# MLP up-projection rewritten as a one-level Strassen–Winograd product over pairs of hidden tiles, with activations and the residual kept in DRAM

A Trainium2 kernel in Tile, reviewed for correctness before it was run.

## The reference

~~~python
import math
import jax, jax.numpy as jnp
from jax import lax
import numpy as np
D_MODEL = 1024
BATCH = 1
SEQ = 1024
DEPTH = 1
GRID_W = 64
CTX_LEN = 256
LRU_WIDTH = 1024
LRU_HEADS = 8
LRU_HEAD_DIM = LRU_WIDTH // LRU_HEADS
LRU_C = 8.0
CONV_WIDTH = 4
CONV_PAD_LEFT = 2
CONV_PAD_RIGHT = CONV_WIDTH - 1 - CONV_PAD_LEFT
FOURIER_WIDTH = 512
FOURIER_GROUPS = 4
FOURIER_GROUP_DIM = FOURIER_WIDTH // FOURIER_GROUPS
N_BRANCHES = 2
IN_COLS = 2 * LRU_WIDTH + FOURIER_WIDTH + N_BRANCHES * D_MODEL
D_FF = 4 * D_MODEL
N_MOD = 6
EPS = 1e-6
POS_MAX_PERIOD = 10000.0
kernel_name = "hybrid_rglru_fnet_dit_block"
def rms_norm(x, g):
    xf = x.astype(jnp.float32)
    y = xf * lax.rsqrt(jnp.mean(xf * xf, axis=-1, keepdims=True) + EPS)
    return (y * g.astype(jnp.float32)).astype(x.dtype)
def modulate(h, shift, scale):
    return h * (1 + scale) + shift
def sincos_1d(pos, dim):
    half = dim // 2
    freqs = jnp.exp(-math.log(POS_MAX_PERIOD) * jnp.arange(half, dtype=jnp.float32) / half)
    ang = pos[:, None] * freqs[None, :]
    return jnp.concatenate([jnp.sin(ang), jnp.cos(ang)], axis=-1)
def grid_pos_embed(n_tokens, dtype):
    rows = n_tokens // GRID_W
    er = sincos_1d(jnp.arange(rows, dtype=jnp.float32), D_MODEL // 2)
    ec = sincos_1d(jnp.arange(GRID_W, dtype=jnp.float32), D_MODEL // 2)
    emb = jnp.concatenate([
        jnp.broadcast_to(er[:, None, :], (rows, GRID_W, D_MODEL // 2)),
        jnp.broadcast_to(ec[None, :, :], (rows, GRID_W, D_MODEL // 2)),
    ], axis=-1)
    return emb.reshape(rows * GRID_W, D_MODEL).astype(dtype)
def depthwise_conv(u, w, b):
    t = u.shape[1]
    up = jnp.pad(u, ((0, 0), (CONV_PAD_LEFT, CONV_PAD_RIGHT), (0, 0)))
    y = b
    for k in range(CONV_WIDTH):
        y = y + up[:, k:k + t] * w[k]
    return y
def rglru_coeffs(xc, w_a, b_a, w_x, b_x, lam):
    bsz, t, _ = xc.shape
    xh = xc.reshape(bsz, t, LRU_HEADS, LRU_HEAD_DIM)
    r = jax.nn.sigmoid(jnp.einsum('bthd,nhde->nbthe', xh, w_a).reshape(2, bsz, t, LRU_WIDTH)
                       + b_a[:, None, None, :])
    i = jax.nn.sigmoid(jnp.einsum('bthd,nhde->nbthe', xh, w_x).reshape(2, bsz, t, LRU_WIDTH)
                       + b_x[:, None, None, :])
    log_a = -LRU_C * r.astype(jnp.float32) * jax.nn.softplus(-lam.astype(jnp.float32))[:, None, None, :]
    a = jnp.exp(log_a)
    mult = jnp.sqrt(-jnp.expm1(2.0 * log_a))
    bterm = mult * (i * xc[None]).astype(jnp.float32)
    return a, bterm
def linear_scan(a, b, h0, reverse):
    def combine(l, r):
        a_l, b_l = l
        a_r, b_r = r
        return a_l * a_r, a_r * b_l + b_r
    a_cum, h = lax.associative_scan(combine, (a, b), reverse=reverse, axis=1)
    return h + a_cum * h0[:, None, :]
def bidir_rglru(xc_ctx, xc_lat, w_a, b_a, w_x, b_x, lam):
    a_c, b_c = rglru_coeffs(xc_ctx, w_a, b_a, w_x, b_x, lam)
    zeros = jnp.zeros((xc_ctx.shape[0], LRU_WIDTH), jnp.float32)
    h_cf = linear_scan(a_c[0], b_c[0], zeros, reverse=False)
    h_cb = linear_scan(a_c[1], b_c[1], zeros, reverse=True)
    a_l, b_l = rglru_coeffs(xc_lat, w_a, b_a, w_x, b_x, lam)
    h_lf = linear_scan(a_l[0], b_l[0], h_cf[:, -1], reverse=False)
    h_lb = linear_scan(a_l[1], b_l[1], h_cb[:, 0], reverse=True)
    return h_cf, h_cb, (h_lf + h_lb).astype(xc_lat.dtype)
def fourier_mix(u):
    bsz, t, _ = u.shape
    ug = u.astype(jnp.float32).reshape(bsz, t, FOURIER_GROUPS, FOURIER_GROUP_DIM)
    y = jnp.fft.fft2(ug, axes=(1, 3), norm="ortho").real
    return y.reshape(bsz, t, FOURIER_WIDTH).astype(u.dtype)
def split_in_cols(u):
    ux = u[..., :LRU_WIDTH]
    uy = u[..., LRU_WIDTH:2 * LRU_WIDTH]
    uf = u[..., 2 * LRU_WIDTH:2 * LRU_WIDTH + FOURIER_WIDTH]
    ug = u[..., 2 * LRU_WIDTH + FOURIER_WIDTH:]
    return ux, uy, uf, ug
def branch_merge(y_lru, uy, uf, ug, w_lru_out, w_f_out, w_out):
    y_a = (y_lru * jax.nn.gelu(uy)) @ w_lru_out
    y_b = fourier_mix(uf) @ w_f_out
    g = jax.nn.sigmoid(ug)
    merged = g[..., :D_MODEL] * y_a + g[..., D_MODEL:] * y_b
    return merged @ w_out
def sq_relu_mlp(h, w1, w2):
    return jnp.square(jax.nn.relu(h @ w1)) @ w2
def setup_inputs(seed: int = 0) -> dict:
    key = jax.random.key(seed)
    ks = jax.random.split(key, 24)
    f32 = jnp.float32
    nrm = lambda k, shape, fan_in: jax.random.normal(k, shape, f32) * (fan_in ** -0.5)
    u = jax.random.uniform(ks[12], (DEPTH, 2, LRU_WIDTH), f32, minval=0.9, maxval=0.999)
    s = u ** (1.0 / LRU_C)
    lam = jnp.log(s) - jnp.log1p(-s)
    return {
        "x": jax.random.normal(ks[0], (BATCH, SEQ, D_MODEL), f32),
        "c": jax.random.normal(ks[1], (BATCH, D_MODEL), f32),
        "ctx": jax.random.normal(ks[2], (BATCH, CTX_LEN, D_MODEL), f32),
        "c_ctx": jax.random.normal(ks[3], (D_MODEL,), f32),
        "w_mod": nrm(ks[4], (DEPTH, D_MODEL, N_MOD * D_MODEL), D_MODEL),
        "b_mod": 0.01 * jax.random.normal(ks[5], (DEPTH, N_MOD * D_MODEL), f32),
        "g_mix": 1.0 + 0.05 * jax.random.normal(ks[6], (DEPTH, D_MODEL), f32),
        "w_in": nrm(ks[7], (DEPTH, D_MODEL, IN_COLS), D_MODEL),
        "conv_w": nrm(ks[8], (DEPTH, CONV_WIDTH, LRU_WIDTH), CONV_WIDTH),
        "conv_b": 0.01 * jax.random.normal(ks[9], (DEPTH, LRU_WIDTH), f32),
        "w_a": nrm(ks[10], (DEPTH, 2, LRU_HEADS, LRU_HEAD_DIM, LRU_HEAD_DIM), LRU_HEAD_DIM),
        "b_a": 0.01 * jax.random.normal(ks[11], (DEPTH, 2, LRU_WIDTH), f32),
        "w_x": nrm(ks[13], (DEPTH, 2, LRU_HEADS, LRU_HEAD_DIM, LRU_HEAD_DIM), LRU_HEAD_DIM),
        "b_x": 0.01 * jax.random.normal(ks[14], (DEPTH, 2, LRU_WIDTH), f32),
        "lam": lam,
        "w_lru_out": nrm(ks[15], (DEPTH, LRU_WIDTH, D_MODEL), LRU_WIDTH),
        "w_f_out": nrm(ks[16], (DEPTH, FOURIER_WIDTH, D_MODEL), FOURIER_WIDTH),
        "w_out": nrm(ks[17], (DEPTH, D_MODEL, D_MODEL), D_MODEL),
        "g_mlp": 1.0 + 0.05 * jax.random.normal(ks[18], (DEPTH, D_MODEL), f32),
        "w1": nrm(ks[19], (DEPTH, D_MODEL, D_FF), D_MODEL),
        "w2": nrm(ks[20], (DEPTH, D_FF, D_MODEL), D_FF),
        "g_final": 1.0 + 0.05 * jax.random.normal(ks[21], (D_MODEL,), f32),
    }
def reference(x, c, ctx, c_ctx, w_mod, b_mod, g_mix, w_in, conv_w, conv_b, w_a, b_a, w_x, b_x,
              lam, w_lru_out, w_f_out, w_out, g_mlp, w1, w2, g_final):
    n_lat = x.shape[1]
    x = x + grid_pos_embed(n_lat, x.dtype)[None]
    for i in range(DEPTH):
        last = i == DEPTH - 1
        mod_l = [m[:, None, :] for m in jnp.split(jax.nn.silu(c) @ w_mod[i] + b_mod[i], N_MOD, axis=-1)]
        mod_c = jnp.split(jax.nn.silu(c_ctx) @ w_mod[i] + b_mod[i], N_MOD, axis=-1)
        sh1, sc1, gt1, sh2, sc2, gt2 = mod_l
        sh1c, sc1c, gt1c, sh2c, sc2c, gt2c = mod_c
        h_lat = modulate(rms_norm(x, g_mix[i]), sh1, sc1)
        h_ctx = modulate(rms_norm(ctx, g_mix[i]), sh1c, sc1c)
        ux_l, uy_l, uf_l, ug_l = split_in_cols(h_lat @ w_in[i])
        if last:
            ux_c = h_ctx @ w_in[i][:, :LRU_WIDTH]
        else:
            ux_c, uy_c, uf_c, ug_c = split_in_cols(h_ctx @ w_in[i])
        xc_l = depthwise_conv(ux_l, conv_w[i], conv_b[i])
        xc_c = depthwise_conv(ux_c, conv_w[i], conv_b[i])
        h_cf, h_cb, y_lru_l = bidir_rglru(xc_c, xc_l, w_a[i], b_a[i], w_x[i], b_x[i], lam[i])
        x = x + gt1 * branch_merge(y_lru_l, uy_l, uf_l, ug_l, w_lru_out[i], w_f_out[i], w_out[i])
        x = x + gt2 * sq_relu_mlp(modulate(rms_norm(x, g_mlp[i]), sh2, sc2), w1[i], w2[i])
        if not last:
            y_lru_c = (h_cf + h_cb).astype(ctx.dtype)
            ctx = ctx + gt1c * branch_merge(y_lru_c, uy_c, uf_c, ug_c, w_lru_out[i], w_f_out[i], w_out[i])
            ctx = ctx + gt2c * sq_relu_mlp(modulate(rms_norm(ctx, g_mlp[i]), sh2c, sc2c), w1[i], w2[i])
    return rms_norm(x, g_final)
_drawn_inputs = setup_inputs
def setup_inputs(seed=0):
    import zlib
    import numpy as np
    out = dict(_drawn_inputs(seed))
    spreads = {}
    factors = {'conv_b': 4.135, 'b_a': 55.934, 'b_x': 22.208}
    for name, (base, spread) in spreads.items():
        noise = np.random.default_rng([zlib.crc32(name.encode()), seed]).standard_normal(out[name].shape)
        drawn = base * np.exp(spread * noise) if base else spread * noise
        out[name] = __import__('jax').numpy.asarray(drawn.astype(out[name].dtype))
    for name, factor in factors.items():
        out[name] = (out[name] * factor).astype(out[name].dtype)
    return out
~~~

## The kernel before

This version passed the check below.

Parts that the change does not touch are left out, as marked.

~~~python
import math
from contextlib import ExitStack, contextmanager
import numpy as np
import concourse.bass as bass
import concourse.tile as tile
from concourse import mybir
from concourse._compat import with_exitstack
from concourse.masks import make_identity
F32 = mybir.dt.float32
F32R = mybir.dt.float32r
BF16 = mybir.dt.bfloat16
I32 = mybir.dt.int32
AF = mybir.ActivationFunctionType
ALU = mybir.AluOpType
P = 128
D = 1024
T = 1024
TC = 256
TL = T + TC
KT = 8
FF = 4096
HB = 512
NK = 258
PAGE = 1032
EPS = 1e-6
PRIO = 600
GC0 = math.sqrt(2.0 / math.pi)
GC1 = GC0 * 0.044715
V_C, V_CC, V_GMIX, V_GMLP, V_CW, V_CB, V_BA, V_BX, V_LAM = 0, 8, 16, 24, 32, 64, 72, 88, 104
V_SH1, V_SC1, V_SH2, V_SC2 = 120, 128, 136, 144
NV = 152
WIN_UY, WIN_UF, WIN_GA, WIN_GB = 8, 16, 20, 28
# ... lines 33 to 35 left out
def block_kernel(es: ExitStack, tc: tile.TileContext, a, out):
    nc = tc.nc
    V, S, PE = nc.vector, nc.scalar, nc.tensor
    dma = nc.sync.dma_start
    const = es.enter_context(tc.tile_pool(name="const", bufs=1))
    wp = es.enter_context(tc.tile_pool(name="wp", bufs=4))
    sm = es.enter_context(tc.tile_pool(name="sm", bufs=4))
    pg = es.enter_context(tc.tile_pool(name="pg", bufs=24))
    psum = es.enter_context(tc.tile_pool(name="psum", bufs=3, space=bass.MemoryType.PSUM))
    dram = es.enter_context(tc.tile_pool(name="dram", bufs=1, space=bass.MemoryType.DRAM))
    uid = [0]
    def nm(s):
        uid[0] += 1
        return f"{s}_{uid[0]}"
    def page(shape, dt=F32, pool=None, tag="s"):
        return (pool or pg).tile(shape, dt, tag=tag, name=nm("pg"))
    def mm_ps():
        return psum.tile([P, 1024], F32, tag="mm", name=nm("mm"))
    def sm_ps():
        return psum.tile([P, HB], F32, tag="sm", name=nm("smp"), bufs=2)
    def wr_tile():
        return wp.tile([P, 1024], F32, tag="wr", name=nm("wr"))
    def tiny(w, dt=F32):
        return sm.tile([P, 32], dt, tag="tiny", name=nm("tiny"), bufs=12)[:, 0:w]
    def split(src, hi, lo):
        return S.activation(hi, src, AF.Copy), V.tensor_tensor(lo, src, f32(hi), ALU.subtract)
    @contextmanager
    def after(*ops):
        with ExitStack() as st:
            for o in ops:
                st.enter_context(tc.issue_after(o.ins))
            yield
    class Stream:
        def __init__(self, items):
            self.items, self.raw, self.done, self.i = items, [], [], 0
        def take(self, prio=PRIO):
            if prio is not None:
                with tc.high_priority(offset=prio):
                    self.ahead()
            w = self.done[self.i]
            self.done[self.i] = None
            self.i += 1
            return w
        def ahead(self, split_to=None, load_to=None):
            while len(self.raw) < min(self.i + 4 if load_to is None else load_to, len(self.items)):
                src, shape = self.items[len(self.raw)]
                r = wr_tile()[:, 0:shape[1] * shape[2]]
                dma(r, src)
                self.raw.append(r)
            while len(self.done) < min(self.i + 3 if split_to is None else split_to, len(self.items)):
                j = len(self.done)
                r, shape = self.raw[j], self.items[j][1]
                h, l = (wp.tile([P, 1024], F32R, tag=t, name=nm(t), bufs=n)[:, 0:shape[1] * shape[2]]
                        for t, n in (("wh", 3), ("wl", 3)))
                if shape[1] == 5:
                    V.tensor_tensor(r[:, 256:512], r[:, 0:256], r[:, 256:512], ALU.add)
                    V.scalar_tensor_tensor(r[:, 0:256], r[:, 0:256], 2.0, r[:, 256:512], ALU.mult, ALU.subtract)
                split(r, h, l)
                self.done.append([t.rearrange("p (a b) -> p a b", b=shape[2]) for t in (h, l)])
    W8 = (P, KT, P)
    order = [(a["win"][WIN_UF + g], W8) for g in range(4)]
    order += [(a["win"][WIN_GA + m], W8) for m in range(KT - 1)]
    order += [(a["win"][0], W8), (a["win"][WIN_GA + KT - 1], W8)]
    for h in range(KT):
        order.append((a["wg"][h], (P, 4, P)))
        if h + 1 < KT:
            order.append((a["win"][h + 1], W8))
        order += [(a["win"][WIN_UY + h], W8), (a["wf"][h], (P, 5, P)), (a["win"][WIN_GB + h], W8)]
    order += [(a["wlo"][m], W8) for m in range(KT)]
    order += [(a["w1"][f], W8) for f in range(FF // P)]
    weights = Stream(order)
    def passes(w, x):
        return ((w[0], x[0]), (w[0], x[1]), (w[1], x[0]))
    ident = const.tile([P, P], F32, name="ident")
    make_identity(nc, ident)
    ones = const.tile([P, 1], F32, name="ones")
    V.memset(ones, 1.0)
    eps = const.tile([P, 1], F32, name="eps")
    V.memset(eps, EPS)
    pv = const.tile([P, NV], F32, name="pv")
    half = const.tile([P, 48], F32, name="half")
    def col(i, t=pv):
        return t[:, i:i + 1]
    def prep_vectors():
        for r0, n in ((0, 120), (120, 32)):
            raw = wr_tile()[:, 0:P]
            dma(raw[0:n], a["vecs"][r0:r0 + n])
            ps = sm_ps()
            PE.transpose(ps[:, 0:n], raw[0:n], ident[0:n, 0:n])
            V.tensor_copy(pv[:, r0:r0 + n], ps[:, 0:n])
        t = tiny(16)
        S.activation(t, pv[:, 0:16], AF.Tanh, scale=0.5)
        V.scalar_tensor_tensor(t, t, 1.0, pv[:, 0:16], ALU.add, ALU.mult)
        V.tensor_scalar(silu, t, 0.5, None, ALU.mult)
        V.tensor_scalar(half[:, 0:32], pv[:, V_BA:V_BA + 32], 0.5, None, ALU.mult)
        t2 = tiny(16)
        V.tensor_scalar(t2[:, 0:8], pv[:, V_SC1:V_SC1 + 8], 1.0, None, ALU.add)
        V.tensor_tensor(gb[:, 0:8], t2[:, 0:8], pv[:, V_GMIX:V_GMIX + 8], ALU.mult)
        V.tensor_scalar(t2[:, 8:16], pv[:, V_SC2:V_SC2 + 8], 1.0, None, ALU.add)
        V.tensor_tensor(gb[:, 8:16], t2[:, 8:16], pv[:, V_GMLP:V_GMLP + 8], ALU.mult)
    silu = const.tile([P, 16], F32, name="silu")
    gb = const.tile([P, 16], F32, name="gb")
    lneg = const.tile([P, 16], F32, name="lneg")
    lhalf = const.tile([P, 16], F32, name="lhalf")
    def prep_lam():
        lam = pv[:, V_LAM:V_LAM + 16]
        ab, z, d, s2, acc = tiny(16), tiny(16), tiny(16), tiny(16), tiny(16)
        V.scalar_tensor_tensor(ab, lam, -1.0, lam, ALU.mult, ALU.max)
        S.activation(z, ab, AF.Exp, scale=-1.0)
        V.tensor_scalar(d, z, 2.0, None, ALU.add)
        V.reciprocal(d, d)
        V.tensor_tensor(z, z, d, ALU.mult)
        V.tensor_tensor(s2, z, z, ALU.mult)
        V.tensor_scalar(acc, s2, 1.0 / 17, 1.0 / 15, ALU.mult, ALU.add)
        for k in (13, 11, 9, 7, 5, 3, 1):
            V.tensor_tensor(acc, acc, s2, ALU.mult)
            V.tensor_scalar(acc, acc, 1.0 / k, None, ALU.add)
        V.tensor_tensor(acc, acc, z, ALU.mult)
        V.tensor_scalar(d, lam, -1.0, 0.0, ALU.mult, ALU.max)
        V.scalar_tensor_tensor(acc, acc, 2.0, d, ALU.mult, ALU.add)
        V.tensor_scalar(lneg, acc, -4.0, None, ALU.mult)
        V.tensor_scalar(lhalf, acc, -2.0, None, ALU.mult)
    def rstd(ss):
        r = tiny(ss.shape[1])
        S.activation(r, ss, AF.Sqrt, scale=1.0 / D, bias=eps)
        V.reciprocal(r, r)
        return r
    def square_sum(src, dst):
        j = sm.tile([P, 1024], BF16, tag="jk", name=nm("jk"), bufs=2)
        S.activation(j[:, 0:src.shape[1]], src, AF.Square, accum_out=dst)
    ga_d = dram.tile([KT, P, T], F32, name="ga_d")
    z_d = dram.tile([KT, P, T], F32, name="z_d")
    gt_d = dram.tile([2, D], F32, name="gt_d")
    gyb_d = dram.tile([KT, P, T], F32, name="gyb_d")
    mod = const.tile([P, 64], F32, name="mod")
    M_SH1, M_GS1, M_SHC, M_GSC, M_SH2, M_GS2 = 0, 8, 16, 24, 32, 40
    gacc, nacc = const.tile([P, D], F32, name="gacc"), [0]
    def gemv_load(kp, new):
        wm = [new([P, 2, 4 * P]) for _ in range(4)]
        for i in range(4):
            dma(wm[i], a["wm0"][kp, :, 2 * i:2 * i + 2, :])
        return wm
    def gemv_acc(wm, which, acc=None, ks=range(KT)):
        if acc is None:
            acc = gacc[:, 4 * P * (nacc[0] % 2):4 * P * (nacc[0] % 2 + 1)]
            nacc[0] += 1
        for k in ks:
            sc = col(8 * which + k, silu)
            w = wm[k // 2][:, k % 2, :]
            if k == 0:
                V.tensor_scalar(acc, w, sc, None, ALU.mult)
            else:
                V.scalar_tensor_tensor(acc, w, sc, acc, ALU.mult, ALU.add)
        return acc
    def gemv_cols(kp, which, acc, ps=None):
        ps = sm_ps() if ps is None else ps
        for j in range(4):
            PE.matmul(ps[:, j:j + 1], acc[:, P * j:P * (j + 1)], ones, start=True, stop=True)
        b, kt = (M_SH1, M_SHC)[which] + 2 * kp, 2 * kp
        d = mod[:, b + 8:b + 10]
        V.tensor_tensor(mod[:, b:b + 2], ps[:, 0:4:2], pv[:, V_SH1 + kt:V_SH1 + kt + 2], ALU.add)
        V.tensor_tensor(d, ps[:, 1:4:2], pv[:, V_GMIX + kt:V_GMIX + kt + 2], ALU.mult)
        V.tensor_tensor(d, d, gb[:, kt:kt + 2], ALU.add)
    class Gemvs:
        def __init__(self):
            self.order, self.k, self.acc = [1, 2, 0, 3], 0, gacc
        def steps(self, n, last=None):
            if self.k == KT:
                self.reduce()
            with after(*([last] if last else [])):
                for k in range(self.k, self.k + n):
                    w = wr_tile()
                    dma(w, a["wm1"][k, :, self.order[0] * D:(self.order[0] + 1) * D])
                    if k == 0:
                        V.tensor_scalar(self.acc, w, col(k, silu), None, ALU.mult)
                    else:
                        V.scalar_tensor_tensor(self.acc, w, col(k, silu), self.acc, ALU.mult, ALU.add)
                    self.k = k + 1
        def reduce(self):
            c0 = self.order.pop(0)
            self.k = 0
            if c0 in (0, 3):
                self.rows(c0 // 3)
            else:
                self.cols(c0)
        def rows(self, i):
            br = wr_tile()
            dma(br[0:1], a["brow"][i:i + 1])
            for h in range(2):
                s = slice(h * HB, (h + 1) * HB)
                ps = sm_ps()
                PE.matmul(ps[0:1], ones, self.acc[:, s], start=True, stop=True)
                V.tensor_tensor(br[0:1, s], br[0:1, s], ps[0:1], ALU.add)
            dma(gt_d[i:i + 1], br[0:1])
        def cols(self, c0):
            ps = sm_ps()
            for k in range(KT):
                PE.matmul(ps[:, k:k + 1], self.acc[:, k * P:(k + 1) * P], ones, start=True, stop=True)
            if c0 == 1:
                V.tensor_tensor(mod[:, M_SH2:M_SH2 + 8], ps[:, 0:8], pv[:, V_SH2:V_SH2 + 8], ALU.add)
            else:
                d = mod[:, M_GS2:M_GS2 + 8]
                V.tensor_tensor(d, ps[:, 0:8], pv[:, V_GMLP:V_GMLP + 8], ALU.mult)
                V.tensor_tensor(d, d, gb[:, 8:16], ALU.add)
    gv = Gemvs()
    hT = [[page([P, T], F32R) for _ in range(2)] for _ in range(KT)]
    hC, ab = [], []
    a64 = const.tile([P, 2, 2, NK], F32R, tag="gt", name="a64")
    def lat_mm(ps, w, k):
        for i, (l, r) in enumerate(passes(w, hT[k])):
            for h in range(2):
                PE.matmul(ps[:, h * HB:(h + 1) * HB], l[:, k, :], r[:, h * HB:(h + 1) * HB],
                          start=k == 0 and i == 0, stop=k == KT - 1 and i == 2)
    def mm_lat(prio=PRIO):
        w = weights.take(prio)
        ps = mm_ps()
        for k in range(KT):
            lat_mm(ps, w, k)
        return ps
    with tc.tile_pool(name="xp", bufs=16, reuse_waits="tile") as xp:
        def xpage(shape, dt=F32):
            return page(shape, dt, xp, "x")
        er, ersel, ec2 = xpage([16, HB]), xpage([16, T]), xpage([P, HB])
        prep_vectors()
        for t, n in ((er, "er"), (ersel, "sel"), (ec2, "ec2")):
            dma(t, a[n])
        ers, selr = xpage([16, 2, HB], F32R), xpage([16, T], F32R)
        V.tensor_copy(selr, ersel)
        split(er, ers[:, 0], ers[:, 1])
        xs, ss, pos = [], tiny(8), []
        for i in range(KT):
            xs.append(xpage([P, D]))
            dma(xs[i], a["x"][i * P:(i + 1) * P])
        wm = [gemv_load(0, page)]
        weights.ahead(0, 3)
        wm.append(gemv_load(1, page))
        for i in range(KT):
            if i < 6:
                if i % 2 == 0:
                    ps = mm_ps()
                pos.append(ps[:, (i % 2) * HB:(i % 2 + 1) * HB])
            else:
                pos.append(sm_ps())
            for j in range(2):
                PE.matmul(pos[i], selr[:, i * P:(i + 1) * P], ers[:, j], start=j == 0, stop=j == 1)
        rs = []
        def add_pos(i):
            V.tensor_tensor(xs[i][:, 0:HB], xs[i][:, 0:HB], pos[i], ALU.add)
            V.tensor_tensor(xs[i][:, HB:D], xs[i][:, HB:D], ec2, ALU.add)
            square_sum(xs[i], ss[:, i:i + 1])
            rs.append(tiny(1))
            S.activation(rs[i], ss[:, i:i + 1], AF.Sqrt, scale=1.0 / D, bias=eps)
        def normalise(i):
            V.reciprocal(rs[i], rs[i])
            if i % 2 == 0 or i == KT - 1:
                S.activation(xs[i], xs[i], AF.Copy, scale=rs[i])
            else:
                V.tensor_scalar(xs[i], xs[i], rs[i], None, ALU.mult)
        def transposed(kt):
            pss = [sm_ps() for _ in range(2)]
            for h in range(2):
                for i in range(4):
                    PE.transpose(pss[h][:, i * P:(i + 1) * P], xs[4 * h + i][:, kt * P:(kt + 1) * P], ident)
            return pss
        def modulate(kt, pss, between=None):
            hf = xpage([P, T])
            for h in range(2):
                s = slice(h * HB, (h + 1) * HB)
                S.activation(hf[:, s], pss[h], AF.Identity, scale=col(M_GS1 + kt, mod), bias=col(M_SH1 + kt, mod))
                if between:
                    split(hf[:, s], *(t[:, s] for t in hT[kt]))
                    between(h)
            if not between:
                split(hf, *hT[kt])
        with tc.manual_schedule(engines={mybir.EngineType.PE, mybir.EngineType.DVE, mybir.EngineType.Activation}):
            S.activation(tiny(1), eps, AF.Sqrt)
            for i in range(KT):
# ... lines 313 to 320 left out
            pt = transposed(0)
            weights.ahead(1, 3)
            weights.ahead(2, 3)
            gemv_cols(0, 0, acc, mm_ps())
            acc = gemv_acc(wm[1], 0, None, (0, 1))
            modulate(0, pt, lambda h: gemv_acc(wm[1], 0, acc, (2,)) if h == 0 else None)
            pt = transposed(1)
            weights.ahead(3, 3)
# ... lines 329 to 361 left out
        dcs = sm.tile([P, 130], F32, tag="dcs", name="dcs", bufs=1)
        dma(dcs, a["dcs"])
        dch = sm.tile([P, 130], F32R, tag="dch", name="dch", bufs=1)
        dcl = sm.tile([P, 130], F32R, tag="dcl", name="dcl", bufs=1)
# ... lines 366 to 373 left out
        e256 = sm.tile([P, 2, 2], F32, tag="e256", name="e256", bufs=1)
        pq = [[page([P, 4, 256], F32R, xp, "x") for _ in range(2)] for _ in range(2)]
        p64 = sm.tile([P, 4, 4], F32, tag="p64", name="p64", bufs=1)
# ... lines 377 to 421 left out
        def ctx_in(kt):
# ... lines 423 to 425 left out
            hf = sm.tile([P, TC], F32, tag="jk", name=nm("hfc"), bufs=2)
# ... lines 427 to 452 left out
        es256 = sm.tile([P, 3], F32, tag="es256", name="es256", bufs=1)
# ... lines 454 to 485 left out
    with tc.tile_pool(name="lp", bufs=14, reuse_waits="tile") as lp:
        def lt(dt=F32, n=TL):
            return lp.tile([P, n], dt, tag="l" if n == TL else "t", name=nm("l"), bufs=12 if n == TL else 2)
# ... lines 489 to 509 left out
        def gates(hd, xc, xh, xl):
# ... lines 511 to 526 left out
            for d in range(2):
# ... lines 528 to 535 left out
                V.scalar_tensor_tensor(ti, ti, 1.0, xc, ALU.add, ALU.mult)
                st.append((tr, ti, q))
            for d in range(2):
                q = st[d][2]
                S.activation(q, q, AF.Sqrt, scale=-0.25)
            for d in range(2):
                tr, ti, q = st[d]
                V.tensor_tensor(ti, ti, q, ALU.mult)
                if d == 0:
                    V.tensor_tensor_scan(q[:, T:TL], tr[:, T:TL], ti[:, T:TL], 0.0, ALU.mult, ALU.add)
                    V.tensor_tensor_scan(q[:, 0:T], tr[:, 0:T], ti[:, 0:T], q[:, TL - 1:TL], ALU.mult, ALU.add)
                else:
                    rv = lambda t, lo, hi: t[:, lo:hi][:, ::-1]
                    V.tensor_tensor_scan(rv(q, T, TL), rv(tr, T, TL), rv(ti, T, TL), 0.0, ALU.mult, ALU.add)
                    V.tensor_tensor_scan(rv(q, 0, T), rv(tr, 0, T), rv(ti, 0, T), q[:, T:T + 1], ALU.mult, ALU.add)
                hs.append(q)
            y = hs[0][:, 0:T]
            return y, V.tensor_tensor(y, y, hs[1][:, 0:T], ALU.add)
        def gelu_out(hd, y):
            ps = mm_lat(PRIO if hd + 1 < KT else None)
            t = lt(n=T)
            S.activation(t, ps, AF.Square, scale=math.sqrt(GC1))
            V.scalar_tensor_tensor(t, t, GC0, ps, ALU.add, ALU.mult)
            S.activation(t, t, AF.Tanh)
            V.scalar_tensor_tensor(t, t, 1.0, ps, ALU.add, ALU.mult)
            V.scalar_tensor_tensor(t, t, 0.5, y, ALU.mult, ALU.mult)
            if hd + 1 < KT:
                dma(z_d[hd], t)
            return t
        def fourier_out(m):
            prio = PRIO if m + 1 < KT else None
            if prio is None:
                with tc.high_priority(offset=PRIO):
                    weights.ahead(weights.i + 2)
            w5 = weights.take(prio)
            uv = []
            for s in range(2):
                ps = mm_ps()
                for par in range(2):
                    o = ps[:, par * HB:par * HB + NK]
                    n = 0
                    for ct in range(2):
                        t = ab[2 * s + ct]
                        w = [x[:, 2 * (1 - s) + ct, :] for x in w5]
                        for l, r in passes(w, (t[:, 0, par, :], t[:, 1, par, :])):
                            PE.matmul(o, l, r, start=n == 0, stop=s == 1 and n == 5)
                            n += 1
                    if s == 0:
                        w = [x[:, 4, :] for x in w5]
                        for i, (l, r) in enumerate(passes(w, (a64[:, 0, par, :], a64[:, 1, par, :]))):
                            PE.matmul(o, l, r, start=False, stop=i == 2)
                uv.append(ps)
            U, W = uv
            yb = lt(n=T)
            lo, hi = (slice(0, 513, 2), slice(1, 512, 2)), (slice(1022, 513, -2), slice(1023, 512, -2))
            ulo, uhi = (slice(0, 257), slice(HB, HB + 256)), (slice(1, 256), slice(HB, HB + 256))
            with tc.high_priority(offset=150):
                for p in range(2):
                    S.activation(yb[:, lo[p]], U[:, ulo[p]], AF.Copy)
                    S.activation(yb[:, hi[p]], U[:, uhi[p]], AF.Copy)
                for p in range(2):
                    V.tensor_tensor(yb[:, lo[p]], yb[:, lo[p]], W[:, ulo[p]], ALU.subtract)
                    V.tensor_tensor(yb[:, hi[p]], yb[:, hi[p]], W[:, uhi[p]], ALU.add)
            g = lt(n=T)
            if prio is None:
                w = weights.take(prio)
                pss = [sm_ps() for _ in range(2)]
                for k in range(KT):
                    for i, (l, r) in enumerate(passes(w, hT[k])):
                        for h in range(2):
                            PE.matmul(pss[h], l[:, k, :], r[:, h * HB:(h + 1) * HB],
                                      start=k == 0 and i == 0, stop=k == KT - 1 and i == 2)
                weights.ahead()
                for h in range(2):
                    S.activation(g[:, h * HB:(h + 1) * HB], pss[h], AF.Tanh, scale=0.5)
            else:
                S.activation(g, mm_lat(prio), AF.Tanh, scale=0.5)
            V.scalar_tensor_tensor(yb, g, 1.0, yb, ALU.add, ALU.mult)
            dma(gyb_d[m], yb)
        def load_z(k):
            hi, lo = page([P, T], F32R), page([P, T], F32R)
            r = wr_tile()
            dma(r, z_d[k])
            split(r, hi, lo)
            return hi, lo
        z = []
        cur = conv(0)
        merge_gate(KT - 1, lambda shape: lt(n=T))
        for hd in range(KT):
            y, last = gates(hd, *cur)
            if hd + 1 < KT:
                cur = conv(hd + 1)
            else:
                z += [load_z(k) for k in range(2)]
            t = gelu_out(hd, y)
            if hd + 1 < KT:
                gv.steps(4, last)
            fourier_out(hd)
        z += [load_z(k) for k in range(2, 4)]
        hi, lo = page([P, T], F32R), page([P, T], F32R)
        split(t, hi, lo)
        zlast = (hi, lo)
    with tc.tile_pool(name="yp", bufs=17, reuse_waits="tile") as yp:
        def ypage(shape, dt=F32):
            return page(shape, dt, yp, "y")
        z += [load_z(k) for k in range(4, KT - 1)]
        z.append(zlast)
        gt = const.tile([P, D], F32, tag="gt", name="gt1")
        dma(gt, gt_d[0].partition_broadcast(P))
        def load_split(src, hi, lo, gate=None):
            r = wr_tile()[:, 0:src.shape[1]]
            dma(r, src)
            if gate is not None:
                V.tensor_tensor(r, r, gate, ALU.mult)
            split(r, hi, lo)
        def load_wo(dh, k):
            s = slice(dh * HB, (dh + 1) * HB)
            t = (page if dh else ypage)([P, 2, HB], F32R)
            load_split(a["w_out"][k * P:(k + 1) * P, s], t[:, 0], t[:, 1])
            return t
        merged, wo = [], [[], []]
        def merge_mm(ps, w, k0, k1):
            for k in range(k0, k1):
                for i, (l, r) in enumerate(passes(w, z[k])):
                    for h in range(2):
                        PE.matmul(ps[:, h * HB:(h + 1) * HB], l[:, k, :], r[:, h * HB:(h + 1) * HB],
                                  start=k == 0 and i == 0, stop=k == KT - 1 and i == 2)
        def merge_out(m, ps):
            gm, gy = (wr_tile() for _ in range(2))
            dma(gm, ga_d[m])
            dma(gy, gyb_d[m])
            V.scalar_tensor_tensor(gm, gm, 1.0, ps, ALU.add, ALU.mult)
            V.tensor_tensor(gy, gy, gm, ALU.add)
            pool = page if m < 4 else ypage
            hi, lo = pool([P, T], F32R), pool([P, T], F32R)
            S.activation(hi, gy, AF.Copy, scale=0.5)
            V.scalar_tensor_tensor(lo, gy, 0.5, f32(hi), ALU.mult, ALU.subtract)
            merged.append((hi, lo))
        pss, ws = [mm_ps() for _ in range(2)], [weights.take() for _ in range(2)]
        for k0, k1 in ((0, 4), (4, 8)):
            for ps, w in zip(pss, ws):
                merge_mm(ps, w, k0, k1)
        for m in range(KT):
            if m >= 2:
                pss.append(mm_ps())
                merge_mm(pss[m], weights.take(), 0, KT)
            merge_out(m, pss[m])
            if m >= 4:
                wo[0] += [load_wo(0, 2 * (m - 4) + k) for k in range(2)]
        x2 = [page([P, D]) for _ in range(KT)]
        h2 = [[None] * KT for _ in range(2)]
        ss2 = tiny(8)
        xn = [None] * KT
        def norm_tile(i):
            square_sum(x2[i], ss2[:, i:i + 1])
            r = rstd(ss2[:, i:i + 1])
            xn[i] = ypage([P, D])
            V.tensor_scalar(xn[i], x2[i], r, None, ALU.mult)
        def norm_half(h):
            for kt in range(KT):
                ps = sm_ps()
                for i in range(4):
                    PE.transpose(ps[:, i * P:(i + 1) * P], xn[4 * h + i][:, kt * P:(kt + 1) * P], ident)
                hf = sm.tile([P, HB], F32, tag="jk", name=nm("hf"), bufs=2)
                if kt % 2:
                    V.tensor_scalar(hf, ps, col(M_GS2 + kt, mod), col(M_SH2 + kt, mod), ALU.mult, ALU.add)
                else:
                    S.activation(hf, ps, AF.Identity, scale=col(M_GS2 + kt, mod), bias=col(M_SH2 + kt, mod))
                t = (page if h else ypage)([P, 2, HB], F32R)
                split(hf, t[:, 0], t[:, 1])
                h2[h][kt] = t
        def out_mm(ps, dh, i, k0, k1):
            for k in range(k0, k1):
                m = [t[:, i * P:(i + 1) * P] for t in merged[k]]
                for j, (l, r) in enumerate(passes(m, (wo[dh][k][:, 0], wo[dh][k][:, 1]))):
                    PE.matmul(ps, l, r, start=k == 0 and j == 0, stop=k == KT - 1 and j == 2)
        for i in range(KT):
            dma(x2[i], a["x"][i * P:(i + 1) * P])
        for dh in range(2):
            s = slice(dh * HB, (dh + 1) * HB)
            pss = []
            def out_ps():
                t = mm_ps()
                pss.extend([t[:, 0:HB], t[:, HB:2 * HB]])
            if dh == 0:
                out_ps()
                for k0, k1 in ((0, 7), (7, 8)):
                    for i in range(2):
                        out_mm(pss[i], dh, i, k0, k1)
            for i in range(KT):
                if i >= len(pss):
                    out_ps()
                if dh or i >= 2:
                    out_mm(pss[i], dh, i, 0, KT)
                g = sm.tile([P, HB], F32, tag="jk", name=nm("g"), bufs=2)
                if dh == 0:
                    pos = page([P, D])
                    dma(pos, a["pos"][i * P:(i + 1) * P])
                    V.tensor_tensor(x2[i], x2[i], pos, ALU.add)
                    if i % 2 == 0:
                        gv.steps(1)
                    if i >= 2:
                        wo[1].append(load_wo(1, i - 2))
                    if i == KT - 1:
                        wo[1] += [load_wo(1, k) for k in (6, 7)]
                with tc.high_priority(offset=150 if dh else 0):
                    V.tensor_tensor(g, pss[i], gt[:, s], ALU.mult)
                    V.tensor_tensor(x2[i][:, s], x2[i][:, s], g, ALU.add)
                if dh == 1:
                    norm_tile(i)
                    if i == 3:
                        norm_half(0)
        gv.reduce()
        norm_half(1)
        gt2 = const.tile([P, D], F32, tag="gt", name="gt2")
        dma(gt2, gt_d[1].partition_broadcast(P))
        def ff1(ps, w, h):
            for k in range(KT):
                for i, (l, r) in enumerate(passes(w, (h2[h][k][:, 0], h2[h][k][:, 1]))):
                    PE.matmul(ps[:, h * HB:(h + 1) * HB], l[:, k, :], r,
                              start=k == 0 and i == 0, stop=k == KT - 1 and i == 2)
        def act(ps):
            r = ypage([P, T])
            S.activation(r, ps, AF.Relu)
            hi, lo = ypage([P, T], F32R), ypage([P, T], F32R)
            S.activation(hi, r, AF.Square)
            V.tensor_tensor(r, r, r, ALU.mult)
            V.tensor_tensor(lo, r, f32(hi), ALU.subtract)
            return hi, lo
        def load_w2(f):
            hi, lo = page([P, D], F32R), page([P, D], F32R)
            load_split(a["w2"][f * P:(f + 1) * P], hi, lo, gt2)
            return hi, lo
        def ff2(ps, i, f0, f1, hs=(0, 1)):
            for f in range(f0, f1):
                l2 = [t[:, i * P:(i + 1) * P] for t in av[f]]
                for j, (l, r) in enumerate(passes(l2, wv[f])):
                    for h in hs:
                        PE.matmul(ps[h], l, r[:, h * HB:(h + 1) * HB],
                                  start=f == 0 and j == 0, stop=f == CH - 1 and j == 2)
        def halves(ps):
            return ps[:, 0:HB], ps[:, HB:2 * HB]
        def finish(i):
            square_sum(x2[i], ssf[:, i:i + 1])
            r = rstd(ssf[:, i:i + 1])
            V.scalar_tensor_tensor(x2[i], x2[i], r, gfin, ALU.mult, ALU.mult)
            dma(out[i * P:(i + 1) * P], x2[i])
        CH = 4
        NC = FF // P // CH
        ssf = tiny(8)
        for c in range(NC):
            av, wv = [], []
            if c == 0:
                ws, pss = [weights.take() for _ in range(3)], [mm_ps() for _ in range(3)]
                for h in range(2):
                    for w, ps in zip(ws, pss):
                        ff1(ps, w, h)
                for j, ps in enumerate(pss):
                    av.append(act(ps))
                    wv.append(load_w2(j))
            for f in range(len(av), CH):
                w, ps = weights.take(), mm_ps()
                for h in range(2):
                    ff1(ps, w, h)
                av.append(act(ps))
                wv.append(load_w2(c * CH + f))
            pss = [mm_ps() for _ in range(2)]
            for f0, f1 in ((0, CH - 1), (CH - 1, CH)):
                for i in range(2):
                    ff2(halves(pss[i]), i, f0, f1)
            if c == NC - 1:
                gfin = wr_tile()
                dma(gfin, a["g_final"].partition_broadcast(P))
            for i in range(KT):
                if c == NC - 1 and i == KT - 1:
                    psl = [sm_ps() for _ in range(2)]
                    for h in range(2):
                        ff2(psl, i, 0, CH, (h,))
                else:
                    if i >= 2:
                        pss.append(mm_ps())
                        ff2(halves(pss[i]), i, 0, CH)
                    V.tensor_tensor(x2[i], x2[i], pss[i], ALU.add)
                if c == NC - 1 and i:
                    finish(i - 1)
        i = KT - 1
        hs = (slice(0, HB), slice(HB, D))
        xg = wr_tile()
        st = tiny(2)
        for h, s in enumerate(hs):
            V.tensor_tensor(x2[i][:, s], x2[i][:, s], psl[h], ALU.add)
            square_sum(x2[i][:, s], st[:, h:h + 1])
            V.tensor_tensor(xg[:, s], x2[i][:, s], gfin[:, s], ALU.mult)
        V.tensor_tensor(ssf[:, i:i + 1], st[:, 0:1], st[:, 1:2], ALU.add)
        r = rstd(ssf[:, i:i + 1])
        V.tensor_scalar(xg[:, hs[0]], xg[:, hs[0]], r, None, ALU.mult)
        S.activation(xg[:, hs[1]], xg[:, hs[1]], AF.Copy, scale=r)
        for s in hs:
            dma(out[i * P:(i + 1) * P, s], xg[:, s])
def _sincos(pos, dim):
    half = dim // 2
# ... lines 837 to 839 left out
def _tables():
# ... lines 841 to 843 left out
    c["pos"] = np.concatenate([np.repeat(c["er"], 64, 0), np.tile(ec, (16, 1))], 1)
# ... lines 845 to 870 left out
def _arrays(i):
# ... lines 872 to 879 left out
    d["wlo"] = _pages(r["w_lru_out"][0])
    d["w1"] = _pages(r["w1"][0])
    wa, wx = r["w_a"][0], r["w_x"][0]
    d["wg"] = np.stack([wa[0], wx[0], wa[1], wx[1]], 0).transpose(1, 2, 0, 3)
# ... lines 884 to 888 left out
    wf = r["w_f_out"][0].reshape(4, P, D)
    wl = wf[:, 0:64]
    wr = np.concatenate([np.zeros_like(wf[:, 0:1]), wf[:, :64:-1]], 1)
    m = np.zeros((KT, P, 5, P), wf.dtype)
    for s, w in enumerate((wl, wr)):
        w = w.reshape(2, P, KT, P)
        m[:, :, 2 * s:2 * s + 2, :] = w.transpose(2, 1, 0, 3)
# ... lines 896 to 899 left out
def kernel(**inputs):
    import concourse.bacc as bacc
    from concourse.bass_utils import run_bass_kernel_spmd
    nc = bacc.Bacc("TRN2", target_bir_lowering=False, num_devices=1, dynamic_dma_scratch_size=2048)
    arrays = _arrays(inputs)
    feed, aps = {}, {}
    for n, v in arrays.items():
        feed[f"in_{n}"] = v
        aps[n] = nc.dram_tensor(f"in_{n}", v.shape, mybir.dt.from_np(v.dtype), kind="ExternalInput").ap()
    out = nc.dram_tensor("out", (T, D), F32, kind="ExternalOutput").ap()
    with tile.TileContext(nc) as tc:
        block_kernel(tc, aps, out)
    res = run_bass_kernel_spmd(nc, [feed], core_ids=[0])
    return np.asarray(res.results[0]["out"]).reshape(1, T, D)
~~~

## The change

The up-projection `h @ w1` is TensorE-bound, so each pair of 128-wide hidden tiles is treated as a 2x2 block product with the two contraction halves and the two token halves. It is formed with seven block products instead of eight. The token-side sums T1..T4 are built once and split into hi/lo float32r. The weight-side sums are built per `Pair` one step ahead, and the order on TensorE, VectorE and ScalarE is fixed by hand. To free SBUF, the residual `x2` is parked in `x2_d` and the squared-ReLU activations go through `act_d`, from which the down-projection reloads them.

~~~diff
--- before.py
+++ after.py
@@ -101,9 +101,8 @@
         if h + 1 < KT:
             order.append((a["win"][h + 1], W8))
         order += [(a["win"][WIN_UY + h], W8), (a["wf"][h], (P, 5, P)), (a["win"][WIN_GB + h], W8)]
     order += [(a["wlo"][m], W8) for m in range(KT)]
-    order += [(a["w1"][f], W8) for f in range(FF // P)]
     weights = Stream(order)
     def passes(w, x):
         return ((w[0], x[0]), (w[0], x[1]), (w[1], x[0]))
     ident = const.tile([P, P], F32, name="ident")
@@ -166,8 +165,10 @@
     ga_d = dram.tile([KT, P, T], F32, name="ga_d")
     z_d = dram.tile([KT, P, T], F32, name="z_d")
     gt_d = dram.tile([2, D], F32, name="gt_d")
     gyb_d = dram.tile([KT, P, T], F32, name="gyb_d")
+    x2_d = dram.tile([KT, P, D], F32, name="x2_d")
+    act_d = dram.tile([FF // P, P, T], F32, name="act_d")
     mod = const.tile([P, 64], F32, name="mod")
     M_SH1, M_GS1, M_SHC, M_GSC, M_SH2, M_GS2 = 0, 8, 16, 24, 32, 40
     gacc, nacc = const.tile([P, D], F32, name="gacc"), [0]
     def gemv_load(kp, new):
@@ -690,21 +691,43 @@
             square_sum(x2[i], ss2[:, i:i + 1])
             r = rstd(ss2[:, i:i + 1])
             xn[i] = ypage([P, D])
             V.tensor_scalar(xn[i], x2[i], r, None, ALU.mult)
-        def norm_half(h):
-            for kt in range(KT):
-                ps = sm_ps()
-                for i in range(4):
-                    PE.transpose(ps[:, i * P:(i + 1) * P], xn[4 * h + i][:, kt * P:(kt + 1) * P], ident)
-                hf = sm.tile([P, HB], F32, tag="jk", name=nm("hf"), bufs=2)
-                if kt % 2:
-                    V.tensor_scalar(hf, ps, col(M_GS2 + kt, mod), col(M_SH2 + kt, mod), ALU.mult, ALU.add)
-                else:
-                    S.activation(hf, ps, AF.Identity, scale=col(M_GS2 + kt, mod), bias=col(M_SH2 + kt, mod))
-                t = (page if h else ypage)([P, 2, HB], F32R)
-                split(hf, t[:, 0], t[:, 1])
-                h2[h][kt] = t
+            dma(x2_d[i], x2[i])
+        def norm_block(kt, h, dst, on_vector):
+            ps = sm_ps()
+            for i in range(4):
+                PE.transpose(ps[:, i * P:(i + 1) * P], xn[4 * h + i][:, kt * P:(kt + 1) * P], ident)
+            if on_vector:
+                V.tensor_scalar(dst, ps, col(M_GS2 + kt, mod), col(M_SH2 + kt, mod), ALU.mult, ALU.add)
+            else:
+                S.activation(dst, ps, AF.Identity, scale=col(M_GS2 + kt, mod), bias=col(M_SH2 + kt, mod))
+        hf, tb = [], {n: [None] * 4 for n in ("b11", "b21", "b22", "t1", "t2", "t3", "t4")}
+        def norm_half0():
+            for k in range(4):
+                hf.append(page([P, 2, HB]))
+                for j in range(2):
+                    norm_block(k + 4 * j, 0, hf[k][:, j], j == 1)
+                    t = ypage([P, 2, HB], F32R)
+                    split(hf[k][:, j], t[:, 0], t[:, 1])
+                    tb[("b11", "b21")[j]][k] = (t[:, 0], t[:, 1])
+        def norm_half1(k):
+            g, t12, t34 = ypage([P, 2, HB]), *(wr_tile().rearrange("p (a b) -> p a b", b=HB) for _ in range(2))
+            for j in range(2):
+                norm_block(k + 4 * j, 1, g[:, j], False)
+            b11, b21, b12, b22 = hf[k][:, 0], hf[k][:, 1], g[:, 0], g[:, 1]
+            V.tensor_tensor(t12[:, 0], b12, b11, ALU.subtract)
+            V.tensor_tensor(t12[:, 1], b22, t12[:, 0], ALU.subtract)
+            V.tensor_tensor(t34[:, 0], b22, b12, ALU.subtract)
+            V.tensor_tensor(t34[:, 1], b21, t12[:, 1], ALU.subtract)
+            t = page([P, 2, HB], F32R)
+            split(b22, t[:, 0], t[:, 1])
+            tb["b22"][k] = (t[:, 0], t[:, 1])
+            for src, names in ((t12, ("t1", "t2")), (t34, ("t3", "t4"))):
+                hi, lo = page([P, 2, HB], F32R), page([P, 2, HB], F32R)
+                split(src, hi, lo)
+                for j, n in enumerate(names):
+                    tb[n][k] = (hi[:, j], lo[:, j])
         def out_mm(ps, dh, i, k0, k1):
             for k in range(k0, k1):
                 m = [t[:, i * P:(i + 1) * P] for t in merged[k]]
                 for j, (l, r) in enumerate(passes(m, (wo[dh][k][:, 0], wo[dh][k][:, 1]))):
@@ -743,25 +766,149 @@
                     V.tensor_tensor(x2[i][:, s], x2[i][:, s], g, ALU.add)
                 if dh == 1:
                     norm_tile(i)
                     if i == 3:
-                        norm_half(0)
+                        norm_half0()
         gv.reduce()
-        norm_half(1)
         gt2 = const.tile([P, D], F32, tag="gt", name="gt2")
         dma(gt2, gt_d[1].partition_broadcast(P))
-        def ff1(ps, w, h):
-            for k in range(KT):
-                for i, (l, r) in enumerate(passes(w, (h2[h][k][:, 0], h2[h][k][:, 1]))):
-                    PE.matmul(ps[:, h * HB:(h + 1) * HB], l[:, k, :], r,
-                              start=k == 0 and i == 0, stop=k == KT - 1 and i == 2)
-        def act(ps):
-            r = ypage([P, T])
-            S.activation(r, ps, AF.Relu)
+        class Pair:
+            def __init__(self, n):
+                self.n, self.w = n, {}
+            def load(self):
+                self.r = [wr_tile() for _ in range(2)]
+                for j, r in enumerate(self.r):
+                    dma(r, a["w1"][2 * self.n + j])
+            def put(self, src, names, hi, lo):
+                split(src, hi, lo)
+                for j, n in enumerate(names):
+                    self.w[n] = tuple(t[:, j * HB:(j + 1) * HB] for t in (hi, lo))
+            def hl(self, early=False):
+                if early:
+                    return ypage([P, 2 * HB], F32R), ypage([P, 2 * HB], F32R)
+                return tuple(wp.tile([P, 1024], F32R, tag=t, name=nm(t), bufs=3) for t in ("wh", "wl"))
+            def top(self, early=False):
+                self.put(self.r[0], ("a11", "a12"), *self.hl(early))
+            def sums13(self):
+                self.x = [ypage([P, 2 * HB]) for _ in range(2)]
+                (a11, a12), (a21, a22) = ([r[:, j * HB:(j + 1) * HB] for j in range(2)] for r in self.r)
+                self.q = a11, a12, a21, a22
+                V.tensor_tensor(self.x[0][:, 0:HB], a21, a22, ALU.add)
+                V.tensor_tensor(self.x[1][:, 0:HB], a11, a21, ALU.subtract)
+            def sums24(self):
+                a11, a12, a21, a22 = self.q
+                V.tensor_tensor(self.x[0][:, HB:], self.x[0][:, 0:HB], a11, ALU.subtract)
+                V.tensor_tensor(self.x[1][:, HB:], a12, self.x[0][:, HB:], ALU.subtract)
+            def s12(self):
+                self.put(self.x[0], ("s1", "s2"), *self.hl())
+            def s34(self):
+                self.put(self.x[1], ("s3", "s4"), *self.hl())
+            def last(self):
+                t = ypage([P, 2 * HB], F32R)
+                self.put(self.q[3], ("a22",), t[:, 0:HB], t[:, HB:])
+            def mm(self, ps, wn, tn, first):
+                for k in range(4):
+                    w = [t[:, k * P:(k + 1) * P] for t in self.w[wn]]
+                    for i, (l, r) in enumerate(passes(w, tb[tn][k])):
+                        PE.matmul(ps, l, r, start=first and k == 0 and i == 0, stop=k == 3 and i == 2,
+                                  skip_group_check=not first)
+            def p1(self):
+                ps = mm_ps()
+                self.A, self.B = ps[:, 0:HB], ps[:, HB:2 * HB]
+                self.e = (ypage if self.n else page)([P, 2 * HB])
+                self.mm(self.A, "a11", "b11", True)
+                S.activation(self.e[:, 0:HB], self.A, AF.Copy)
+            def p2(self):
+                self.f1 = page([P, T])
+                self.mm(self.A, "a12", "b21", False)
+                S.activation(self.f1[:, 0:HB], self.A, AF.Relu)
+            def p6(self):
+                self.mm(self.B, "s2", "t2", True)
+                V.tensor_tensor(self.e[:, HB:], self.e[:, 0:HB], self.B, ALU.add)
+            def p5(self):
+                self.C = sm_ps()
+                self.mm(self.C, "s1", "t1", True)
+            def p7(self):
+                self.f2 = page([P, T])
+                self.mm(self.B, "s3", "t3", False)
+                V.tensor_tensor(self.f2[:, HB:], self.e[:, 0:HB], self.B, ALU.add)
+                V.tensor_tensor(self.f2[:, HB:], self.f2[:, HB:], self.C, ALU.add)
+            def p3(self):
+                self.mm(self.C, "s4", "b22", False)
+                V.tensor_tensor(self.f1[:, HB:], self.e[:, HB:], self.C, ALU.add)
+                self.put_out(self.f1, 0)
+            def p4(self):
+                self.mm(self.B, "a22", "t4", False)
+            def out4(self):
+                V.tensor_tensor(self.f2[:, 0:HB], self.e[:, 0:HB], self.B, ALU.add)
+                self.put_out(self.f2, 1)
+            def put_out(self, t, j):
+                V.scalar_tensor_tensor(t, t, 0.0, t, ALU.max, ALU.mult)
+                dma(act_d[2 * self.n + j], t)
+        NP = FF // P // 2
+        pr = [Pair(n) for n in range(NP)]
+        with tc.high_priority(offset=PRIO):
+            pr[0].load()
+            pr[0].top()
+            pr[0].sums13()
+            pr[0].sums24()
+            pr[0].s12()
+            pr[0].s34()
+            pr[0].last()
+        with tc.manual_schedule(engines={mybir.EngineType.PE, mybir.EngineType.DVE, mybir.EngineType.Activation}):
+            pr[1].load()
+            pr[0].p1()
+            norm_half1(0)
+            pr[1].top(True)
+            pr[0].p2()
+            norm_half1(1)
+            pr[1].p1()
+            norm_half1(2)
+            pr[1].p2()
+            norm_half1(3)
+            pr[1].sums13()
+            pr[0].p6()
+            pr[1].sums24()
+            pr[1].s12()
+            pr[0].p5()
+            pr[2].load()
+            pr[0].p7()
+            pr[1].s34()
+            pr[1].last()
+            pr[0].p3()
+            pr[0].p4()
+            for n in range(1, NP):
+                c, nx = pr[n], pr[n + 1] if n + 1 < NP else None
+                if n > 1:
+                    c.p1()
+                pr[n - 1].out4()
+                if nx:
+                    nx.sums13()
+                c.p6()
+                if nx:
+                    nx.sums24()
+                c.p5()
+                if nx:
+                    nx.s12()
+                c.p7()
+                if n > 1:
+                    c.p2()
+                if nx:
+                    nx.top()
+                c.p3()
+                if nx:
+                    nx.s34()
+                    nx.last()
+                if n + 2 < NP:
+                    pr[n + 2].load()
+                c.p4()
+            pr[NP - 1].out4()
+        for i in range(KT):
+            x2[i] = page([P, D])
+            dma(x2[i], x2_d[i])
+        def load_act(f):
             hi, lo = ypage([P, T], F32R), ypage([P, T], F32R)
-            S.activation(hi, r, AF.Square)
-            V.tensor_tensor(r, r, r, ALU.mult)
-            V.tensor_tensor(lo, r, f32(hi), ALU.subtract)
+            load_split(act_d[f], hi, lo)
             return hi, lo
         def load_w2(f):
             hi, lo = page([P, D], F32R), page([P, D], F32R)
             load_split(a["w2"][f * P:(f + 1) * P], hi, lo, gt2)
@@ -784,22 +931,12 @@
         NC = FF // P // CH
         ssf = tiny(8)
         for c in range(NC):
             av, wv = [], []
-            if c == 0:
-                ws, pss = [weights.take() for _ in range(3)], [mm_ps() for _ in range(3)]
-                for h in range(2):
-                    for w, ps in zip(ws, pss):
-                        ff1(ps, w, h)
-                for j, ps in enumerate(pss):
-                    av.append(act(ps))
-                    wv.append(load_w2(j))
-            for f in range(len(av), CH):
-                w, ps = weights.take(), mm_ps()
-                for h in range(2):
-                    ff1(ps, w, h)
-                av.append(act(ps))
-                wv.append(load_w2(c * CH + f))
+            for f in range(CH):
+                with tc.high_priority(offset=PRIO):
+                    av.append(load_act(c * CH + f))
+                    wv.append(load_w2(c * CH + f))
             pss = [mm_ps() for _ in range(2)]
             for f0, f1 in ((0, CH - 1), (CH - 1, CH)):
                 for i in range(2):
                     ff2(halves(pss[i]), i, f0, f1)
~~~

## The check

The check is the build for the chip, then a run in the instruction-level simulator with its race detector on. The run must end, and the outputs must be finite and agree with the reference within bounds. The ways it can end:

A. it passes
B. a data race: two accesses to the same memory (SBUF, PSUM or DRAM) that nothing orders, a PSUM bank conflict among them
C. a semaphore race: a wait that different increments can meet, or an increment or clear that is not ordered with a wait and can change what the wait sees
D. deadlock or hang: instructions wait on each other for ever, whether the build finds the cycle, the simulator stops, or the run times out
E. NaN or inf turns up in an output or on the way
F. wrong values: finite, but they differ from the reference by more than the check allows
G. a read of memory that was never written or still holds another tile's data, or an access out of bounds
H. the build refuses the kernel: no space, an operand or instruction that the hardware rules do not allow, or a check of the builder such as low-precision accumulation
I. the chip stops the program with an error

## The review, before the run

**Algebra.** The code builds S1=A21+A22, S2=S1−A11, S3=A11−A21, S4=A12−S2, T1=B12−B11, T2=B22−T1 and T3=B22−B12. Its t4 is B21−T2, the usual T4 negated.
- C11 is P1+P2 in bank A.
- C12 is `e[:, HB:]` (P1+P6) plus C (P5+P3).
- C22 is P1 + B (P6+P7) + C, where C still holds only P5.
- C21 is P1 + B after `p4` adds A22·t4, so the plus sign in `out4` is right.

Expanding all four gives the plain products. `a12` column block k is contraction tile 4+k, matching `norm_block(k + 4 * j, ...)`. `max(t,0)*t` is squared ReLU, also on the half that already went through Relu.

**PSUM.** A and B are the two banks of one `mm` tile, and C is an `sm` bank. A start on B therefore cannot clear A's bits. The second product in each bank uses start=False over the same 512 columns, so it accumulates. The closed group is covered by `skip_group_check=not first`. Reads of A, B and C between products are ordinary tile dependencies. At most two `mm` tiles are live (pair n−1 until `out4`, and pair n) against 3 slots. One C, or two transposes, fit the 2 `sm` slots.

**Slots under the fixed order.** This place deserves the least trust, because a shortage in the hand-ordered block would be a deadlock.
- `pg` (24): `norm_half0` takes 4 `hf` pages while merged (8), wo[1] (8) and x2 (8) fill the pool. The new `dma(x2_d[i], x2[i])` is the last use of x2[0..3], so four pages come free.
- `pg` in the block: `norm_half1` leaves 5 pages per k, 20 in all. The fourth call reaches at most 24 even with hf[3] live (15 + e0 + f1_0 + f1_1 + hf3 + 5). At `pr[0].p7` it is 20 + e0 + f1_0 + f1_1 + f2_0 = 24, exactly full. f2_1 comes after `pr[0].p3` has stored f1_0 and after `out4` has released e0 and f2_0. Later pairs need at most four beyond the 20.
- `yp` (17): b11/b21 take 8, xn4–7 take 4, pair 0's a22 page 1, the early top of pair 1 takes 2, e1 1, and one g. That is 17 at g2 and g3, and each g dies within its call. X0's two pages are gone before the block needs their slots. Afterwards xn4–7 release and the count falls.
- - `yp` before the block: the last three b-tiles wait for xn0–3 or merged 4–7. Merged 4–7 are freed by `out_mm`, which needs none of the blocked work.
- `wh`/`wl` (3): s12 of the next pair follows `c.p5`, top follows `c.p7` or `c.p2`, and s34 follows `c.p3`. Each takes a slot just released. Pair 1's top is in `ypage` because all three are full at that point.
- `wr` (4): pair 1's two raw tiles plus t12/t34 make 4. `pr[2].load()` follows the last `norm_half1`, and each later load follows `nx.last()`.

Program order is thus a feasible serial order, and TensorE, VectorE and ScalarE keep it.

**Coverage.** Pairs 0–2 load before the loop and 3–15 at n=1..13. Pair 1's p1 and p2 run early and are skipped at n=1. The final `out4` is pair 15. Both halves of f1, f2, e, g, t12 and t34 are written before any full read.

**DRAM.** `x2_d` and `act_d` are tiles, so store and reload are ordered. x2 is stored after both column halves are complete. The reloaded x2 (8 pages) plus two chunks of w2 (16) make 24.

**Stream.** Removing w1 leaves exactly the eight `wlo` takes, and `ahead` is bounded by `len(self.items)`.

**Numerics.** All sums are fp32, and every operand is split again with three passes. One Winograd level costs only a small factor.

**Residual doubt.** The remaining risks are how the scheduler treats an exactly full pool, and builder acceptance of `skip_group_check` and of `rearrange` on a whole tile.

A 0.78, B 0.02, C 0.01, D 0.08, E 0.01, F 0.03, G 0.02, H 0.04, I 0.01

Forecast: A

## The result

The version passed the check. It also gave the right result on a Trainium2 chip.

## An earlier try

An earlier version of this change gave wrong values:

~~~text
output 0 (1, 1024, 1024): relative error 5.283e-01 (under 2e-2 is asked for); farthest at (0, 293, 256): 9.96037769317627 for 1.422092318534851
~~~

From that version to this one:

~~~diff
--- before.py
+++ after.py
@@ -824,20 +824,20 @@
             def p6(self):
                 self.mm(self.B, "s2", "t2", True)
                 V.tensor_tensor(self.e[:, HB:], self.e[:, 0:HB], self.B, ALU.add)
             def p5(self):
                 self.C = sm_ps()
                 self.mm(self.C, "s1", "t1", True)
             def p7(self):
                 self.f2 = page([P, T])
                 self.mm(self.B, "s3", "t3", False)
-                V.tensor_tensor(self.e[:, 0:HB], self.e[:, 0:HB], self.B, ALU.add)
-                V.tensor_tensor(self.f2[:, HB:], self.e[:, 0:HB], self.C, ALU.add)
+                V.tensor_tensor(self.f2[:, HB:], self.e[:, 0:HB], self.B, ALU.add)
+                V.tensor_tensor(self.f2[:, HB:], self.f2[:, HB:], self.C, ALU.add)
             def p3(self):
                 self.mm(self.C, "s4", "b22", False)
                 V.tensor_tensor(self.f1[:, HB:], self.e[:, HB:], self.C, ALU.add)
                 self.put_out(self.f1, 0)
             def p4(self):
                 self.mm(self.B, "a22", "t4", False)
             def out4(self):
                 V.tensor_tensor(self.f2[:, 0:HB], self.e[:, 0:HB], self.B, ALU.add)
                 self.put_out(self.f2, 1)
~~~

## Which parts matter

Each of these was run through the same check:

- the change without its part at lines 105 to 105 (from `order += [(a["w1"][f], W8) for f in range(FF // P)]`) of the kernel before: passed the check

## Why

The seven products are combined correctly, and every fixed-order stretch finds its slots. The earlier try decides the riskiest place.

**What `e` must still hold at `out4`.** `p6`, `p7` and `p4` all write bank B. `p7` and `p4` pass `first` as False, so PSUM itself sums P6, then P6+P7, then P6+P7+P4. `out4` computes `V.tensor_tensor(self.f2[:, 0:HB], self.e[:, 0:HB], self.B, ALU.add)`. That is right only while `e[:, 0:HB]` is bare P1, as `p1` wrote it.

The earlier try had `V.tensor_tensor(self.e[:, 0:HB], self.e[:, 0:HB], self.B, ALU.add)` in `p7`. `e` then held P1+P6+P7. The C22 sum read from it was correct, but `out4` added B, which still contained P6+P7. C21 became P1 + 2(P6+P7) + P4.

That block is the odd hidden tile over the first 512 tokens. The reported farthest point, `(0, 293, 256)`, is a token in that half. This version writes the sum into `f2[:, HB:]` and leaves `e` alone. The printed difference between the two versions contains only this, so the cause is pinned.

**The timing of C.** `p7` adds C while it holds only P5, and `p3` then accumulates P3 into it. `c.p7()` stands before `c.p3()` in the code, and Tile orders the writes of `p3` to C after the read in `p7`, so the value read is P5. Were `p3` placed before `p7`, C22 would gain P3 (not run).

**Accumulation bits.** A and B are `ps[:, 0:HB]` and `ps[:, HB:2 * HB]`, 512 fp32 columns each, so each is a whole bank. The Trainium skill's page on PSUM says that a first matmul clears the bits of its whole bank on the quadrants it writes. For n > 1 the start in `p6` falls between `p1` and `p2` on A. Had A and B shared a bank, `p2` would have overwritten P1 instead of adding to it (not run).

**Sign.** `t34[:, 1]` is `b21` minus T2, the negative of the usual T4. The matmul can therefore add where the formula subtracts.

**Slots.** In `yp` (17) the count at the third `norm_half1` is eight b-tiles, xn4–7, pair 0's a22, pair 1's early top (2), `e` of pair 1 and `g`: 17 exactly. `self.e = (ypage if self.n else page)([P, 2 * HB])` keeps pair 0's `e` out of it. With `ypage` for both, the count would be 18, while xn4–7 end only at the fourth `norm_half1`, later in the fixed order. Whether a deadlock would follow was not run.

In `pg` (24), the fourth `norm_half1` reaches 15 + 4 + 5 = 24. The four live pages are e of pair 0, both f1 pages and `hf[3]`. `pr[0].p7` reaches 24 again. Parking the residual with `dma(x2_d[i], x2[i])` is what lets the x2 pages go before the block.

**DRAM.** Both scratch tensors are pool tiles, so Tile orders the reloads after the stores. All 32 tiles of `act_d` are stored, two per pair for 16 pairs.

**The removed list entry.** The run that kept `order += [(a["w1"][f], W8) for f in range(FF // P)]` also passed. Nothing then takes those items. By the code, `ahead` only loads three and splits two of them, and no matmul reads the results. The removal saves work and is not needed for correctness.

**Not settled.** No run tried smaller pools or another order, so the slot margins rest on counting. No run measures how much accuracy the Winograd sums cost beyond staying within bounds.

## On a chip

The result states that this version was also right on a Trainium2 chip, so values are not left open for the inputs run there. What remains is outside both outcomes as shown: speed, the size of the rounding difference, and other inputs. This rests on the result message, which gives no chip timings or error figures.

## The review in hindsight

The forecast was right. The deciding step was to expand each output from what each bank holds at the moment of reading: "C22 is P1 + B (P6+P7) + C, where C still holds only P5" and "C21 is P1 + B after `p4` adds A22·t4". Those two lines cover exactly the place where the earlier try failed, since that try gave C21 the term P6+P7 twice.

The review used "C21 is P1 + B" without saying why `e[:, 0:HB]` is still P1 there. The supporting fact is that nothing after `p1` writes that half. It holds, but it is the fact the earlier version broke, and it deserved its own line.

The slot counts at the full points (17 in `yp`, 24 in `pg`) stand up on recounting, except that `yp` is at 17 at g2 but not at g3: `pr[1].p2()` ends the early top before the fourth `norm_half1`, which leaves 15. The slip is on the safe side, and naming that area as least trustworthy was fair. The note on the stream was correct, and the run that kept the w1 list shows that the pass did not depend on removing it.

## What to carry to other kernels

When several products accumulate in one PSUM bank and are read between them, write down what the bank and each saved partial hold at every read. A running sum kept both in PSUM and in SBUF is counted twice when the two are added, as the earlier try showed. When a fast matrix scheme is rewritten, expand every output block separately, because one block can be right while its neighbour is wrong. Do not issue a start in a bank and quadrant where another block is still to be added to, since on trn2 the start clears the bits of the whole bank on the quadrants written.
